# A change to a kernel

A Trainium2 kernel in raw Bass. Each change is traced through the code before it is run; then its result is given, and at the end why.

## The inputs

From the reference program:

~~~python
D_MODEL = 2048
BATCH = 1
SEQ = 256
DEPTH = 1
N_DN_HEADS = 8
DN_HEAD_DIM = 128
DN_WIDTH = N_DN_HEADS * DN_HEAD_DIM
N_FOURIER_GROUPS = 8
FOURIER_GROUP_DIM = 128
FOURIER_WIDTH = N_FOURIER_GROUPS * FOURIER_GROUP_DIM
CONV_WIDTH = 5
CHUNK = 64
D_FF = 4 * D_MODEL
N_BRANCHES = 2
EPS = 1e-6
SPLIT_SIZES = (DN_WIDTH, DN_WIDTH, DN_WIDTH, DN_WIDTH, FOURIER_WIDTH, 4 * N_DN_HEADS, N_BRANCHES * D_MODEL)
IN_WIDTH = int(sum(SPLIT_SIZES))
SPLIT_POINTS = tuple(int(s) for s in np.cumsum(SPLIT_SIZES)[:-1])
N_MEM = 256
BRANCH_W = 1024
N_BRANCH = 3
CHUNK_2 = 128
SG_GROUPS = 8
SG_GROUP_W = BRANCH_W // SG_GROUPS
SSM_GROUP_W = 16
SSM_GROUPS = BRANCH_W // SSM_GROUP_W
SSM_STATE = 64
XA_HEADS = 4
XA_HEAD_DIM = BRANCH_W // XA_HEADS
N_IN = 7 * BRANCH_W + N_BRANCH * D_MODEL
DT_MIN = 1e-3
DT_MAX = 1e-1
EIG_CLIP = 1e-4
_drawn_inputs = setup_inputs
def setup_inputs(seed=0):
    out = dict(first_inputs(seed))
    for name, value in second_inputs(seed + 1).items():
        if name != "x":
            out[name + "_2"] = value
    return out
def setup_inputs(seed=0):
    import zlib
    import numpy as np
    out = dict(_drawn_inputs(seed))
    spreads = {}
    factors = {'g_mix': 3.306,
     'g_dn_head': 6.559,
     'mem_norm_g_2': 8.0,
     'sg_ln_g_2': 30.955,
     'sg_ln_b_2': 200.0,
     'ssm_a_re_2': 64.0,
     'ssm_a_im_2': 24.024,
     'ssm_log_dt_2': 27.656,
     'ssm_b_re_2': 33.912,
     'ssm_b_im_2': 34.272,
     'ssm_c_re_2': 32.52,
     'ssm_c_im_2': 34.688,
     'glu_w_2': 25.193,
     'glu_b_2': 200.0,
     'g_mlp': 8.0,
     'sg_b_2': 5.139,
     'ssm_d_2': 3.3}
    for name, (base, spread) in spreads.items():
        noise = np.random.default_rng([zlib.crc32(name.encode()), seed]).standard_normal(out[name].shape)
        drawn = base * np.exp(spread * noise) if base else spread * noise
        out[name] = __import__('jax').numpy.asarray(drawn.astype(out[name].dtype))
    for name, factor in factors.items():
        out[name] = (out[name] * factor).astype(out[name].dtype)
    return out
~~~

## The kernel

This version passes the check below. Parts that the changes do not touch are left out, as marked.

~~~python
from contextlib import ExitStack
import numpy as np
import concourse.bass as bass
from concourse import mybir
F32 = mybir.dt.float32
F32R = mybir.dt.float32r
ALU = mybir.AluOpType
ACT = mybir.ActivationFunctionType
AX = mybir.AxisListType
P = 128
T = 256
NT = T // P
D = 2048
KD = D // P
W = 1024
KW = W // P
HD = 128
NW = 512
KU = 4
# ... lines 20 to 23 left out
EARLY = 2
EPS = 1e-6
NPIECE = 8
# ... lines 27 to 32 left out
    add = lambda name, n0, n1, units, by: c.extend((name, n, units, by) for n in range(n0, n1))
# ... lines 34 to 61 left out
CHUNKS = weight_chunks()
INDEX = {(c[0], c[1]): i for i, c in enumerate(CHUNKS)}
# ... lines 64 to 68 left out
def emptied(i, by):
    return EMPTIED[2 * i + (by == "dve")]
def end(name, n):
    return FIRST[INDEX[(name, n)] + 1]
# ... lines 73 to 121 left out
def schedule():
    s = {}
    put_at = lambda place, *step: s.setdefault(place, []).append(step)
    put = lambda slot, *step: put_at(2 * slot + 1, *step)
    f = end("w_f", 1)
    for part in range(4):
# ... lines 128 to 142 left out
        at = end("w_v", half)
# ... lines 144 to 151 left out
    at = 2 * end("w_gate_a", 3) - 1
    for part, place in enumerate((0, 2, 4, 6)):
        put_at(at + place, "heads_norm", part)
    for j in range(4):
        put_at(at + 8 + 2 * j, "heads_in", j)
    put(end("w_dn_up", 0), "load_x")
    for n in range(4):
        if n:
            put_at(0 if n == 1 else 2 * n - 3, "x_in", n)
# ... lines 161 to 168 stand in the diff
    put_at(8, "tables")
# ... lines 170 to 184 stand in the diff
            at = 2 * end("w_mlp_up", 2 * p + j) + 1
# ... lines 186 to 198 stand in the diff
    put(end("xa_wv", 1) + 4, "ssm_small", 1)
    for part in range(2, 11):
        put_at(2 * end("xa_wk", 1) - 2 + 2 * part, "ssm_small", part)
# ... lines 202 to 207 left out
        for part, place in enumerate((0, 2, 3, 5)):
# ... lines 209 to 213 left out
    for part in range(3):
# ... lines 215 to 246 left out
        self.count = 0
    def done(self, *names):
        self.count += 1
        for n in names:
            self.new[n] = (self.key, self.count)
        return 1
    def engine_of(self, name):
        return self.old[name][0] if self.old else "act"
    def at(self, *names):
        marks = [self.old[n] if self.old else ("act", 1) for n in names]
        assert len({key for key, _ in marks}) == 1, names
        return max(value for _, value in marks)
# ... lines 259 to 261 left out
KB = 1024
def build(nc, t_in, out, old, new):
    with ExitStack() as ctx:
        sem = lambda n: ctx.enter_context(nc.semaphore(n))
        base = -(-nc.sbuf_base // 64) * 64
        ctx.enter_context(nc.sbuf_tensor("arena", [P, 52984], F32))
        top = [0]
        def at(name, off, shape, dt=F32):
            return nc.alloc_sbuf_tensor_at(name, shape, dt, offset=base + off)
        def take(name, shape, dt=F32):
            n = int(np.prod(shape[1:])) * (2 if dt == mybir.dt.bfloat16 else 4)
            off = top[0]
            top[0] += -(-n // 64) * 64
            return at(name, off, shape, dt)
        raw = take("raw", [P, RAW, UE])
        w_lo = at("w_lo", 0, [P, RAW, UE], F32R)
# ... lines 278 to 283 stand in the diff
            b_hi.append(take(f"b{i}_hi", [P, KW, T], F32R))
            b_lo.append(take(f"b{i}_lo", [P, KW, T], F32R))
        b_raw = [at(f"b{i}_raw", bb + (16 * i + 8) * KB, [P, KW, T]) for i in range(2)]
        small = take("small", [P, NSMALL - 768])
        levels = take("levels", [P, 768], mybir.dt.bfloat16)
        ts = take("ts", [P, 2, NW])
# ... lines 290 to 293 left out
        cols = {}
# ... lines 295 to 334 left out
        x_rows = region("x_rows", 16, [P, NT, D])
        hidden = region("hidden", 0, [P, NT, W])
        mem_rows = region("mem_rows", 8, [P, D])
        m_hi = region("m_hi", 32, [P, KD, T], F32R)
        m_lo = region("m_lo", 48, [P, KD, T], F32R)
        m_raw = region("m_raw", 48, [P, KD, T])
        stage_b = at("stage_b", bb, [P, 4, NW])
        gain = at("gain", bb + 8 * KB, [P, D])
# ... lines 343 to 373 left out
        acc = ctx.enter_context(nc.psum_tensor("acc", [P, 2, NT, NW], F32))
        banks = ctx.enter_context(nc.psum_tensor("banks", [P, 4, NW], F32))
        spilled = nc.dram_tensor("spilled", [len(SPILLS), NT, P, NW], F32).ap()
        act_done, dve_done, pool_done, pe_done = (sem(f"{e}_done") for e in ("act", "dve", "pool", "pe"))
        done = {"act": act_done, "dve": dve_done, "pool": pool_done, "pe": pe_done}
        landed = [sem(f"landed{i}") for i in range(RAW)]
        hi_split, lo_split = sem("hi_split"), sem("lo_split")
        early_hi, early_lo = sem("early_hi"), sem("early_lo")
        quarter_landed = [sem(f"quarter_landed{k}") for k in range(KU)]
        pe_used = sem("pe_used")
        act_emptied, dve_emptied = sem("act_emptied"), sem("dve_emptied")
        spill_stored = [sem(f"spill_stored{i}") for i in range(RAW)]
        out_stored = sem("out_stored")
        loaded = {n: sem(f"loaded_{n}") for n in (
            "x_0", "x_1", "x_2", "x_3", "small", "rest", "w_sc", "level", "dft", "z", "gate0", "gate1", "x2", "mem", "g_final", "c",
            "u", "b_in", "av", "au", "ag", "ln_gb", "w_sg", "km", "vm", "xq", "xg",
            "glu_b", "bg", "post_g")}
# ... lines 391 to 398 left out
        def wide(ap, m):
            return ap.unsqueeze(2).broadcast_to([ap.shape[0], ap.shape[1], m])
# ... lines 401 to 422 left out
        def a_dst(kt, t):
# ... lines 424 to 426 left out
        def wide_jobs(rows, dst, mode, gains=None, ts_=range(NT), kts=KD):
            return [(rows_src(rows, t, kt), dst(kt, t), mode, gains and wide(gains[:, kt:kt + 4], P))
                    for kt in range(0, kts, 4) for t in ts_]
        RMS = {"x": 80, "mlp": 82, "pre": 84, "mem": 86, "final": 88, "out": 90}
        rms = lambda tag, t: st_[:, RMS[tag] + t:RMS[tag] + t + 1]
        pre_gain = st_[:, 124:140]
        A_FREE = {"heads": end("w_gate_a", 3), "mlp": end("w_dn_up", 3), "pre": end("w_mlp_up", 2 * NPIECE - 1)}
        JOBS = {
            "x": wide_jobs(x_rows, a_dst, "gain", cols["g_mix"]),
            "heads": [((lambda t, kt: lambda q: heads[:, t, kt + q, :])(t, kt), a_dst(kt, t), "gain",
                       cols["g_head"].unsqueeze(2).broadcast_to([P, 4, P]))
# ... lines 438 to 444 stand in the diff
                    a_dst(kt, t), "plain", None) for t in range(NT) for kt in (0, 4)],
# ... lines 446 to 451 stand in the diff
                return lambda k: (b_hi[k // KW][:, k % KW, :], b_lo[k // KW][:, k % KW, :])
            if name in ("w_fourier", "w_branch0"):
# ... lines 454 to 456 left out
            if name.startswith("w_mlp_down"):
# ... lines 458 to 461 left out
            first = KW if name == "w_branch1" else 0
# ... lines 463 to 479 left out
        def _(sp):
# ... lines 481 to 499 left out
            def load_gate(k):
                m = "w_gate_f" if k < 4 else "w_gate_a"
                if k < 2:
                    for n in (2, 3):
                        for t in range(NT):
                            sp.wait_ge(spill_stored[(2 * n + t) % RAW], spills_until("w_gate_a", n, t))
                elif k < 6:
                    sp.wait_ge(dve_emptied, emptied(INDEX[("w_fourier", k - 2)], "dve"))
                else:
                    sp.wait_ge(dve_done, me.at(f"w_dn_up{k - 6}.y"))
                load_spilled(gate_in[:, k % 2], m, k % 4, loaded[f"gate{k % 2}"])
            def load_x():
                sp.wait_ge(act_done, me.at("heads.hi"))
                sp.wait_ge(dve_done, me.at("heads.lo"))
                load(x_rows[:, :, :], t_in["x"].rearrange("t p n -> p t n"), loaded["x2"])
            def load_mem(t):
                if t == 0:
                    sp.wait_ge(pe_done, me.at("y.T"))
                else:
                    sp.wait_ge(dve_done, me.at("mem0.T"))
                    sp.wait_ge(dve_done, me.at("mem0.inv"))
                load(mem_rows[:, :], t_in["mem"][t], loaded["mem"])
            def load_g_final():
# ... lines 523 to 533 stand in the diff
                    sp.wait_ge(spill_stored[2 + t], spills_until("xa_wk", 1, t))
                load(b_in[:, :, :, :], t_in["b_in"], loaded["b_in"])
            def load_av():
                sp.wait_ge(pe_done, me.at("ssm16.y"))
                sp.wait_ge(dve_done, me.at("ssm15.DVE"))
                sp.wait_ge(pool_done, me.at("ssm15.POOL"))
# ... lines 540 to 543 left out
            def load_vm():
                sp.wait_ge(pe_done, me.at("km.T"))
                load_rows(vm, "xa_wv", loaded["vm"])
            def load_xq():
                sp.wait_ge(dve_done, me.at("sg.gated"))
                load_rows(xq_rows, "w2_xq", loaded["xq"])
            def load_xg():
                sp.wait_ge(act_done, me.at("xa3.out"))
                sp.wait_ge(pe_done, me.at("xa3.score"))
# ... lines 553 to 571 left out
            def store(i):
                k = SPILL_OF[i]
                for t in range(NT):
                    sp.wait_ge(act_emptied, emptied(i, "act") - NT + t + 1)
                    b = (NT * k + t) % RAW
                    src = stage_b if CHUNKS[i][0].startswith("xa_w") else stage
# ... lines 578 to 617 left out
        def _(act):
# ... lines 619 to 621 left out
            def split(n):
                act.wait_ge(landed[n % RAW], 16 * (n // RAW + (n % RAW > 0)))
                if n >= HIGH:
                    act.wait_ge(pe_used, n - HIGH + 1)
                act.activation(w_hi[:, n % HIGH, :], raw[:, n % RAW, :], ACT.Copy)\
                   .then_inc(hi_split, 1)
            def quarter(n, k):
                c = slice(k * NW, (k + 1) * NW)
                act.wait_ge(landed[n] if n else quarter_landed[k], 16)
                act.activation(w_hi[:, n, c], raw[:, n, c], ACT.Copy).then_inc(early_hi, 1)
            def job(tag, j):
                src, dst, mode, g = JOBS[tag][j]
                if mode == "plain":
                    act.wait_ge(pe_done, me.at(f"{tag}.{j}.T"))
                    act.activation(dst[0], four(bank_of(tag, j)), ACT.Copy)\
                        .then_inc(act_done, me.done(f"{tag}.{j}.hi", f"{tag}.hi"))
                    return
                k = ts_turn[0] % 2
                ts_turn[0] += 1
                act.wait_ge(dve_done, me.at(f"{tag}.{j}.tmp"))
                act.activation(dst[0], four(ts[:, k, :]), ACT.Copy)\
                    .then_inc(act_done, me.done(f"{tag}.{j}.hi", f"{tag}.hi"))
# ... lines 644 to 650 stand in the diff
                    .then_inc(act_done, me.done(f"hidden{p}.{j}.{t}.hi", f"hidden{p}.{j}.hi"))
            def mem_hi(t, n):
# ... lines 653 to 665 stand in the diff
                    quarter(n, 3)
            def heads_in(j):
                act.wait_ge(pe_used, A_FREE["heads"])
                job("heads", j)
# ... lines 670 to 673 left out
            def empty(i):
                name, n, _, by = CHUNKS[i]
                if by != "act":
                    return
                act.wait_ge(pe_used, FIRST[i + 1])
                norm = "x" if i <= INDEX[("w_gate_a", 3)] else "mlp" if name == "w_mlp_up" else \
                    "mem" if name.startswith("xa_w") else "pre"
                if n == 0:
# ... lines 682 to 684 left out
                    elif name == "w2_bx":
                        act.wait_ge(dve_done, me.at("pre.scale"))
                for t in range(NT):
                    src, func = acc[:, i % 2, t, :], ACT.Copy
                    if name == "w_f":
                        dst = f_rows[:, t, n * NW:(n + 1) * NW]
                    elif name in ("w_q", "w_k", "w_v"):
                        dst = qkv[:, ("w_q", "w_k", "w_v").index(name), t, :]
                        if n == 1 and name == "w_q" and t == 0:
                            act.wait_ge(pe_done, me.at("scan0.3.out.PE"))
                            act.wait_ge(dve_done, me.at("scan0.3.out.DVE"))
# ... lines 696 to 702 stand in the diff
                        if k >= RAW:
                            act.wait_ge(spill_stored[k % RAW], 16 * (k // RAW))
                    act.activation(dst, src, func, scale=rms(norm, t)).then_inc(act_emptied, 1)
            def tables():
                act.wait_ge(loaded["rest"], 16)
                act.wait_ge(loaded["w_sc"], 16)
                act.activation(flat(w_sc_hi[:, :, :]), w_sc[:, :], ACT.Copy).then_inc(act_done, me.done("w_sc.hi"))
                act.wait_ge(loaded["level"], 16)
                act.activation(levels[:, :], level_in[:, :], ACT.Copy).then_inc(act_done, me.done("levels"))
            def xo_in(j):
                act.wait_ge(pe_used, end("w2_gate2", 3))
# ... lines 714 to 758 left out
            def conv_silu(half, x):
# ... lines 760 to 762 left out
                dst = (qT, kT, convT)[x]
# ... lines 764 to 774 left out
            def conv_back(half, x):
                for t in range(NT):
                    act.wait_ge(pe_done, me.at(f"v{half}.T{t}"))
                    for c in range(2):
                        rs = slice(64 * c, 64 * c + 64)
                        act.activation(v_mix[rs, (t + c) % 2], four(bank_of(f"v{half}", t)[rs, :]), ACT.Copy)\
                            .then_inc(act_done, me.done(f"v{half}.rows{t}"))
# ... lines 782 to 793 left out
            def solve_y(half, n):
                for t in range(NT):
                    act.wait_ge(pe_done, me.at(f"solve{half}{t}{n}.Y"))
                    act.activation(per_chunk(t)[AXT], bank_of(f"solveY{half}{t}{n}", 0), ACT.Copy)\
                        .then_inc(act_done, me.done(f"solve{half}{t}{n}.Yc"))
            def scan_new(half, st):
                act.wait_ge(pe_done, me.at(f"scan{half}.{st}.new"))
                act.activation(v_new, bank_of(f"scanN{half}{st}", 0), ACT.Copy)\
                    .then_inc(act_done, me.done(f"scan{half}.{st}.vnew"))
            def ssm_small(part):
                T_ = lambda i: ssm_t[:, i, :]
                if part == 0:
                    act.wait_ge(act_done, me.at("pre.hi"))
                    act.activation(T_(0), cols["log_dt"], ACT.Exp).then_inc(act_done, me.done("ssm.dt"))
                if part == 1:
                    act.wait_ge(dve_done, me.at("ssm.ab"))
                    act.activation(T_(4), T_(1), ACT.Exp).then_inc(act_done, me.done())
                    act.activation(T_(5), T_(1), ACT.Tanh, scale=0.5).then_inc(act_done, me.done())
# ... lines 812 to 825 left out
            def gelu_turn():
# ... lines 827 to 829 left out
                act.activation(b_hi[1][:, :, :], uT[:, :, :], ACT.Copy).then_inc(act_done, me.done("gelu.hi"))
# ... lines 831 to 853 left out
            def glu_rest():
                act.wait_ge(dve_emptied, emptied(INDEX[("glu_w", 1)], "dve"))
                act.activation(flat(glu[:, :, :]), flat(glu[:, :, :]), ACT.Sigmoid)\
                    .then_inc(act_done, me.done("glu.sig"))
            steps = {"tables": tables, "scalars": scalars, "decays": decays, "fourier": fourier, "conv_in": conv_in, "conv_silu": conv_silu, "conv_root": conv_root,
                     "conv_back": conv_back, "decay": decay, "turn": turn, "solve_y": solve_y,
# ... lines 860 to 867 stand in the diff
                     "pre_root": lambda: root("pre", RMS["pre"], NT),
                     "hidden_square": hidden_square,
                     "ssm_small": ssm_small, "ssm_u": ssm_u, "ssm": ssm,
                     "sg_norm": lambda part: root("sgn", 64, NT) if part == 0 else None,
                     "sg_in": lambda j: job("sg", j), "gelu_turn": gelu_turn,
# ... lines 873 to 889 left out
        def _(pool):
# ... lines 891 to 1006 left out
        def _(dve):
# ... lines 1008 to 1014 left out
            def quarter(n, k):
                c = slice(k * NW, (k + 1) * NW)
                dve.wait_ge(early_hi, KU * n + k + 1)
                dve.tensor_tensor(w_lo[:, n, c], raw[:, n, c], w_hi[:, n, c].bitcast(F32), ALU.subtract)\
                    .then_inc(early_lo, 1)
            def job(tag, j, part=None):
                src, dst, mode, g = JOBS[tag][j]
                if mode == "plain":
                    dve.wait_ge(act_done, me.at(f"{tag}.{j}.hi"))
                    dve.tensor_tensor(dst[1], four(bank_of(tag, j)), dst[0].bitcast(F32), ALU.subtract)\
                        .then_inc(dve_done, me.done(f"{tag}.{j}.lo", f"{tag}.lo"))
                    return
                k = ts_turn[0] % 2
                if part != "lo":
                    ts_turn[0] += 1
                else:
                    k = j % 2
                if mode == "gain" and part != "lo":
                    if ts_user[k]:
                        dve.wait_ge(act_done, me.at(f"{ts_user[k]}.hi"))
                        if part == "tmp":
                            dve.wait_ge(dve_done, me.at(f"{ts_user[k]}.lo"))
                    dve.wait_ge(pe_done, me.at(f"{tag}.{j}.T"))
                    dve.tensor_tensor(four(ts[:, k, :]), four(bank_of(tag, j)), g, ALU.mult)\
                        .then_inc(dve_done, me.done(f"{tag}.{j}.tmp"))
                if part == "tmp":
                    return
                dve.wait_ge(act_done, me.at(f"{tag}.{j}.hi"))
                if mode == "gain":
                    dve.wait_ge(dve_done, me.here())
# ... lines 1045 to 1061 stand in the diff
                dve.tensor_tensor(lo, turned_rows, hi.bitcast(F32), ALU.subtract)\
                    .then_inc(dve_done, me.done(f"hidden{p}.{j}.lo"))
            def heads_in(j):
                dve.wait_ge(pe_used, A_FREE["heads"])
                job("heads", j)
            def stats_in(rows, n, base=0):
                for t, r in enumerate(rows):
                    o = base + 24 * t + 6 * n
                    dve.bn_stats(st_[:, o:o + 6], r[:, n * NW:(n + 1) * NW]).then_inc(dve_done, me.done())
# ... lines 1071 to 1087 left out
                dve.reciprocal(st_[:, out_:out_ + n], st_[:, out_:out_ + n]).then_inc(dve_done, me.done(tag + ".inv"))
            def rows_in(tag, n):
                if tag == "x":
# ... lines 1091 to 1106 stand in the diff
                    job(tag, 2 * n, "lo")
                    job(tag, 2 * n + 1, "lo")
# ... lines 1109 to 1115 stand in the diff
                job("x", 2 * n + 1, "tmp")
# ... lines 1117 to 1148 stand in the diff
                dve.wait_ge(dve_done, me.here())
                for n in (2 * h, 2 * h + 1):
                    o = 24 * t + 6 * n
                    dve.bn_stats(st_[:, o:o + 6], x_rows[:, t, n * NW:(n + 1) * NW]).then_inc(dve_done, me.done())
            def final_root():
                inverse("final", NT, 4, RMS["final"])
            def pre_root():
                inverse("pre", NT, 4, RMS["pre"])
                dve.wait_ge(act_done, me.at("pre.rinv"))
                c, f = RMS["pre"], RMS["final"]
                dve.tensor_tensor(st_[:, c:c + NT], st_[:, c:c + NT], st_[:, f:f + NT], ALU.mult)\
                    .then_inc(dve_done, me.done("pre.scale"))
            def empty(i):
                name, n, _, by = CHUNKS[i]
                if by != "dve":
                    return
                dve.wait_ge(pe_used, FIRST[i + 1])
                if name[:10] == "w_mlp_down" or name == "w_o":
                    dve.wait_ge(dve_emptied, emptied(i, "dve") - NT)
                cs = slice(n * NW, (n + 1) * NW)
                for t in range(NT):
                    src = acc[:, i % 2, t, :]
                    if name in ("w_fourier", "w_dn_up"):
# ... lines 1172 to 1174 left out
                        dst = y_rows[:, t, cs] if k < 4 else gate_in[:, k % 2, t, :]
# ... lines 1176 to 1388 left out
            def heads_norm(part):
                rows = lambda x: x[:, :, :, :].rearrange("p t h c -> p (t h) c")
# ... lines 1391 to 1605 left out
            def sg_norm(part):
                rows = [av[:, t, :] for t in range(NT)]
# ... lines 1608 to 1662 left out
            def xa_gate():
                dve.wait_ge(act_done, me.at("xa3.out"))
                dve.wait_ge(loaded["xg"], 32)
                dve.tensor_tensor(xqT[:, :, :].rearrange("p (h t) c -> p h t c", t=NT), xqT[:, :, :].rearrange("p (h t) c -> p h t c", t=NT),
                    xg_rows[:, :, :].rearrange("p t (h c) -> p h t c", h=4), ALU.mult)\
                    .then_inc(dve_done, me.done("xo.rows"))
            def xo_in(j):
                dve.wait_ge(pe_used, end("w2_gate2", 3))
# ... lines 1671 to 1678 left out
            def glu_gate():
                dve.wait_ge(dve_done, me.here())
                dve.wait_ge(loaded["bg"], 32)
                dve.tensor_tensor(flat(glu[:, :, :]), flat(glu[:, :, :]), flat(bg_rows[:, :, :]), ALU.mult)\
                    .then_inc(dve_done, me.done("glu.rows"))
            def tables():
                dve.wait_ge(loaded["rest"], 16)
                dve.tensor_tensor(pre_gain, cols["g_final"], cols["pre_g"], ALU.mult).then_inc(dve_done, me.done())
                dve.wait_ge(act_done, me.at("w_sc.hi"))
                dve.tensor_tensor(flat(w_sc_lo[:, :, :]), w_sc[:, :], flat(w_sc_hi[:, :, :]).bitcast(F32), ALU.subtract)\
                    .then_inc(dve_done, me.done("w_sc.lo"))
            steps = {"tables": tables, "scalars": scalars, "fourier": fourier, "conv_in": conv_in,
                     "conv_norm": conv_norm, "conv_root": conv_root, "key_rows": key_rows, "decay": decay, "turn": turn, "solve_x": solve_x,
# ... lines 1692 to 1699 stand in the diff
                     "final_root": final_root, "final_scale": final_scale, "pre_root": pre_root,
                     "hidden_turn": hidden_turn, "hidden_lo": hidden_lo,
                     "ssm_small": ssm_small, "ssm": ssm, "sg_norm": sg_norm, "sg_mix": sg_mix,
                     "sg_in": lambda j: job("sg", j), "gelu_turn": gelu_turn, "xa_score": xa_score,
                     "xa_gate": xa_gate, "xo_in": xo_in, "glu_rest": glu_rest, "glu_gate": glu_gate,
                     "glu_in": lambda j: job("glu", j)}
# ... lines 1706 to 1716 left out
            for t in range(NT):
                src = acc[:, last % 2, t, :]
                if t == 0:
                    dve.wait_ge(pe_done, me.at("last.t0"))
                else:
                    dve.wait_ge(pe_used, UNITS)
# ... lines 1723 to 1734 left out
        def _(pe):
# ... lines 1736 to 1747 left out
            def operand_ready(name, u):
# ... lines 1749 to 1758 left out
                if tag:
                    pe.wait_ge(act_done, me.at(f"{tag}.hi"))
                    pe.wait_ge(dve_done, me.at(f"{tag}.lo"))
            def unit(n, part):
                i = CHUNK_AT[n]
                name, col, units, _ = CHUNKS[i]
# ... lines 1765 to 1767 left out
                if u == 0 and part == 0:
                    if i >= 2:
                        by = CHUNKS[i - 2][3]
                        pe.wait_ge(act_emptied if by == "act" else dve_emptied,
                                   emptied(i - 2, by))
                if part == 0 and n >= EARLY:
                    pe.wait_ge(lo_split, n + 1 - EARLY)
                op = operand(name)
                ks = range(part * KU // 2, (part + 1) * KU // 2)
                order = [(k, t) for k in ks for t in range(NT)]
                if n < EARLY:
                    order = [(k, t) for t in range(NT) for k in ks]
                if n == UNITS - 1:
                    order = [(k, part) for k in range(KU)]
# ... lines 1782 to 1789 stand in the diff
                    tk = slice(t * P, (t + 1) * P)
# ... lines 1791 to 1797 stand in the diff
                if part == 1:
                    ins.then_inc(pe_used, 1)
            def job(tag, j):
                src, _, mode, _ = JOBS[tag][j]
                b = take_bank(tag, j, f"{tag}.{j}." + ("lo" if mode == "plain" else "tmp"))
                for q in range(4):
                    ins = pe.transpose(b[:, q * P:(q + 1) * P], src(q), ident)
                ins.then_inc(pe_done, me.done(f"{tag}.{j}.T", f"{tag}.T"))
            def x_in(n):
                pe.wait_ge(loaded[f"x_{n}"], 16)
                job("x", 2 * n)
                job("x", 2 * n + 1)
            def y_in(n):
                pe.wait_ge(dve_done, me.at(f"w_dn_up{n}.y"))
# ... lines 1812 to 1824 stand in the diff
                job("merge", 2 * n + 1)
            def heads_in(j):
                pe.wait_ge(dve_done, me.at("heads.rows"))
                job("heads", j)
# ... lines 1829 to 1831 left out
            def xo_in(j):
                pe.wait_ge(dve_done, me.at("xo.rows"))
                job("xo", j)
            def glu_in(j):
                pe.wait_ge(dve_done, me.at("glu.rows"))
                job("glu", j)
            def scalars(part):
                if part == 0:
                    pe.wait_ge(loaded["rest"], 16)
                    pe.wait_ge(act_done, me.at("w_sc.hi"))
                    pe.wait_ge(dve_done, me.at("w_sc.lo"))
# ... lines 1843 to 2092 left out
                pe.wait_ge(loaded["xq"], 32)
                turned("xq", lambda t, k: xq_rows[:, t, k * P:(k + 1) * P])
            steps = {"scalars": scalars, "decays": decays, "fourier": fourier, "conv_in": conv_in, "conv_norm": conv_norm,
# ... lines 2096 to 2102 stand in the diff
                     "merge_in": merge_in}
            pe.wait_ge(loaded["small"], 16)
            x_in(0)
# ... lines 2106 to 2181 left out
    for _ in range(2):
# ... lines 2183 to 2186 left out
~~~

## The check

Each version is built for the chip and then run in the instruction-level simulator with its race detector on. The run must end, and the outputs must be finite and agree with the reference within bounds. A version can fail by a data race, a semaphore race, a deadlock, NaN or inf, wrong values, a read of memory that it has not written, or a refusal by the build. The simulator fills memory that was never written with NaN and refuses most reads of bytes that still belong to an earlier tile.

## Change 1, to the kernel above

~~~diff
--- before.py
+++ after.py
@@ -161,8 +161,21 @@
         if n >= EARLY:
             put_at(2 * n - 4, "x_scaled", n)
         put_at(2 * end("w_dn_up", n) + 2, "y_in", n)
-        put(end("w_o", n), "mlp_in", n)
-        put_at(2 * end(f"w_mlp_down{NPIECE - 1}", n) + 2, "pre_in", n)
+        at = 2 * end("w_o", n) + 1
+        put_at(at, "mlp_in", n)
+        if n < 3:
+            for part in range(4):
+                put_at(at + 1 + part, "turn_rows", "mlp", n, part, 4)
+            put_at(at + 5, "turn_gain", "mlp", n)
+            put_at(at + 6, "turn_hi", "mlp", n)
+            put_at(at + 7, "turn_lo", "mlp", n)
+        put_at(2 * end(f"w_mlp_down{NPIECE - 1}", n) + 2, "pre_stats", n)
+        at = 2 * end(f"w_mlp_down{NPIECE - 1}", 0) + 3 + 8 * n
+        for part in range(8):
+            put_at(at + part, "turn_rows", "pre", n, part, 2)
+        put_at(at + 9, "turn_gain", "pre", n)
+        put_at(at + 10, "turn_hi", "pre", n)
+        put_at(at + 12, "turn_lo", "pre", n)
         put_at(2 * end("w_branch1", n) + 2, "merge_in", n)
     put_at(7, "x_stats")
     put_at(8, "x_root")
@@ -170,15 +183,16 @@
     f = end("w_dn_up", 3)
     put(f + 1, "load_mem", 0)
     for t in range(NT):
-        e = end("w_mlp_up", 3 + 2 * t)
+        e = end("w_mlp_up", 3 + 4 * t)
         for part in range(16):
             put_at(2 * e + 9 + part, "mem_turn", t, part)
         for n in range(4):
-            put_at(2 * e + 14 + 4 * n, "mem_gain", t, n)
-            put_at(2 * e + 15 + 4 * n, "mem_hi", t, n)
-            put_at(2 * e + 17 + 4 * n, "mem_lo", t, n)
-        put(e + 15, "mem_root", t)
-    put(end("w_mlp_up", 3) + 16, "load_mem", 1)
+            put_at(2 * e + 10 + 4 * n, "mem_stats", t, n)
+            put_at(2 * e + 26 + 4 * n, "mem_gain", t, n)
+            put_at(2 * e + 27 + 4 * n, "mem_hi", t, n)
+            put_at(2 * e + 29 + 4 * n, "mem_lo", t, n)
+        put(e + 12, "mem_root", t)
+    put(end("w_mlp_up", 3) + 20, "load_mem", 1)
     put(end("w_o", 3) + 1, "mlp_root")
     for p in range(NPIECE):
         for j in range(2):
@@ -186,13 +200,13 @@
             for part in range(8):
                 put_at(at + part, "hidden_turn", p, j, part)
             for t in range(NT):
-                put_at(at + 5 + 4 * t, "hidden_square", p, j, t)
-                put_at(at + 7 + 4 * t, "hidden_lo", p, j, t)
+                put_at(at + 9 + t, "hidden_square", p, j, t)
+                put_at(at + 11 + 2 * t, "hidden_lo", p, j, t)
     a = end(f"w_mlp_down{NPIECE - 1}", 3)
     put(a + 1, "final_root")
     for k in range(4):
-        put(a + 2 + k, "final_scale", k)
-    put(a + 6, "pre_root")
+        put(a + 11 + k, "final_scale", k)
+    put(a + 15, "pre_root")
     p = NPIECE - 1
     put(end(f"w_mlp_down{p}", 2) - 2, "load_g_final")
     put(end("xa_wv", 1) + 2, "ssm_small", 0)
@@ -278,6 +292,7 @@
         w_hi = take("w_hi", [P, HIGH, UE], F32R)
         a_hi = take("a_hi", [P, KD, T], F32R)
         a_lo = take("a_lo", [P, KD, T], F32R)
+        a_raw = at("a_raw", top[0] - 16 * KB, [P, KD, T])
         bb = top[0]
         b_hi, b_lo = [], []
         for i in range(2):
@@ -438,7 +453,6 @@
                       for t in range(NT) for kt in (0, 4)],
             "y": wide_jobs(y_rows, b_dst, "plain"),
             "mlp": wide_jobs(x_rows, a_dst, "gain", cols["g_mlp"]),
-            "pre": wide_jobs(x_rows, a_dst, "gain", pre_gain),
             "sg": wide_jobs(av, b_dst, "plain", kts=KW),
             "glu": wide_jobs(glu, lambda kt, t: a_dst(KW + kt, t), "plain", kts=KW),
             "xo": [((lambda t, kt: lambda q: xqT[:, 2 * ((kt + q) // 2) + t, (q % 2) * P:(q % 2 + 1) * P])(t, kt),
@@ -446,6 +460,8 @@
             "merge": wide_jobs(y_rows, b_dst, "plain"),
         }
         mem_piece = lambda t, n: [x[:, 4 * n:4 * n + 4, t * P:(t + 1) * P] for x in (m_raw, m_hi, m_lo)]
+        a_piece = lambda t, n: [x[:, 4 * n:4 * n + 4, t * P:(t + 1) * P] for x in (a_raw, a_hi, a_lo)]
+        TURN_GAIN = {"mlp": cols["g_mlp"], "pre": pre_gain}
         piece = lambda p, j, t: [x[p % 2][:, 4 * j:4 * j + 4, t * P:(t + 1) * P] for x in (b_raw, b_hi, b_lo)]
         def operand(name):
             if name in ("w_o", "w_out"):
@@ -523,11 +539,11 @@
                 sp.wait_ge(pe_used, end(f"w_mlp_down{NPIECE - 2}", 3))
                 load(gain[:, :], t_in["g_final"], loaded["g_final"])
             def load_c():
-                sp.wait_ge(pe_done, me.at("pre.T"))
+                sp.wait_ge(dve_done, me.at("pre.T"))
                 load(c_in[:, 0], t_in["c_re"], loaded["c"])
                 load(c_in[:, 1], t_in["c_im"], loaded["c"])
             def load_u():
-                sp.wait_ge(pe_done, me.at("pre.T"))
+                sp.wait_ge(dve_done, me.at("pre.T"))
                 load_rows(u_rows, "w2_bx", loaded["u"])
             def load_b():
                 for t in range(NT):
@@ -644,7 +660,7 @@
                 ts_user[k] = f"{tag}.{j}"
             def hidden_square(p, j, t):
                 turned_rows, hi, _ = piece(p, j, t)
-                act.wait_ge(dve_done, me.at(f"hidden{p}.{j}.{t}.T"))
+                act.wait_ge(dve_done, me.at(f"hidden{p}.{j}.T"))
                 act.activation(turned_rows, turned_rows, ACT.Square).then_inc(act_done, me.done())
                 act.wait_ge(act_done, me.here())
                 act.activation(hi, turned_rows, ACT.Copy)\
@@ -653,13 +669,21 @@
                 turned_rows, hi, _ = mem_piece(t, n)
                 act.wait_ge(dve_done, me.at(f"mem{t}.{n}.gain"))
                 act.activation(hi, turned_rows, ACT.Copy).then_inc(act_done, me.done(f"mem{t}.{n}.hi", f"mem{t}.hi"))
+            def turn_hi(tag, n):
+                act.wait_ge(pe_used, A_FREE[tag])
+                for t in range(NT):
+                    turned_rows, hi, _ = a_piece(t, n)
+                    act.wait_ge(dve_done, me.at(f"{tag}.{2 * n + t}.gain"))
+                    act.activation(hi, turned_rows, ACT.Copy)\
+                        .then_inc(act_done, me.done(f"{tag}.{2 * n + t}.hi", f"{tag}.hi"))
             def rows_in(tag, n):
                 if tag in A_FREE:
                     act.wait_ge(pe_used, A_FREE[tag])
                 if tag == "x" and n < EARLY:
                     quarter(n, 0)
+                job(tag, 2 * n)
+                if tag == "x" and n < EARLY:
                     quarter(n, 1)
-                job(tag, 2 * n)
                 job(tag, 2 * n + 1)
                 if tag == "x" and n < EARLY:
                     quarter(n, 2)
@@ -696,7 +720,7 @@
                     elif name == "w_mlp_up":
                         dst, func = hidden[:, t, (n % 2) * NW:(n % 2 + 1) * NW], ACT.Relu
                         if n >= 2 and t == 0:
-                            act.wait_ge(dve_done, me.at(f"hidden{n // 2 - 1}.{n % 2}.1.T"))
+                            act.wait_ge(dve_done, me.at(f"hidden{n // 2 - 1}.{n % 2}.T"))
                     else:
                         k, func = NT * SPILL_OF[i] + t, SPILLED[name]
                         dst = (stage_b if name.startswith("xa_w") else stage)[:, k % RAW, :]
@@ -860,8 +884,8 @@
                      "scan_new": scan_new, "heads_norm": lambda part: root("heads", 64, 16) if part == 1 else None,
                      "heads_in": heads_in,
                      "x_in": lambda n: rows_in("x", n), "y_in": lambda n: rows_in("y", n),
-                     "mlp_in": lambda n: rows_in("mlp", n), "pre_in": lambda n: rows_in("pre", n),
-                     "merge_in": lambda n: rows_in("merge", n), "mem_hi": mem_hi,
+                     "mlp_in": lambda n: rows_in("mlp", n) if n == 3 else None,
+                     "merge_in": lambda n: rows_in("merge", n), "mem_hi": mem_hi, "turn_hi": turn_hi,
                      "x_root": lambda: root("x", RMS["x"], NT), "mlp_root": lambda: root("mlp", RMS["mlp"], NT),
                      "mem_root": lambda t: root(f"mem{t}", RMS["mem"] + t, 1),
                      "final_root": lambda: root("final", RMS["final"], NT),
@@ -1045,17 +1069,57 @@
                 dve.tensor_tensor(dst[1], four(ts[:, k, :]), dst[0].bitcast(F32), ALU.subtract)\
                     .then_inc(dve_done, me.done(f"{tag}.{j}.lo", f"{tag}.lo"))
                 ts_user[k] = f"{tag}.{j}"
+            def turn_strips(rows, raw_rows, first, count, done_as):
+                for o in range(first, first + count):
+                    strip, d = o // 4, o % 4
+                    at, to = slice(32 * strip, 32 * strip + 32), slice(32 * d, 32 * d + 32)
+                    src = rows[at].rearrange("p t (k d i) -> p d t k i", d=4, i=32)[:, d]
+                    dst = raw_rows[to].rearrange("p k (t c) -> p t k c", t=NT)[:, :, :, at]
+                    dve.transpose(dst, src).then_inc(dve_done, me.done(*done_as))
             def hidden_turn(p, j, part):
-                t, strip = part // 4, part % 4
                 if part == 0:
                     dve.wait_ge(act_emptied, emptied(INDEX[("w_mlp_up", 2 * p + j)], "act"))
                     if p == 0 and j == 0:
                         dve.wait_ge(pe_done, me.at("y.T"))
-                at = slice(32 * strip, 32 * strip + 32)
-                rows = hidden[at, t, j * NW:(j + 1) * NW].rearrange("p (g d i) -> p d g i", d=4, i=32)
-                for d in range(4):
-                    out = b_raw[p % 2][32 * d:32 * d + 32, 4 * j:4 * j + 4, t * P + 32 * strip:t * P + 32 * strip + 32]
-                    dve.transpose(out, rows[:, d]).then_inc(dve_done, me.done(f"hidden{p}.{j}.{t}.T"))
+                turn_strips(hidden[:, :, j * NW:(j + 1) * NW], b_raw[p % 2][:, 4 * j:4 * j + 4, :], 2 * part, 2,
+                            (f"hidden{p}.{j}.T",))
+            def turn_rows(tag, n, part, count):
+                if part == 0:
+                    name = "w_o" if tag == "mlp" else f"w_mlp_down{NPIECE - 1}"
+                    dve.wait_ge(dve_emptied, emptied(INDEX[(name, n)], "dve"))
+                    dve.wait_ge(pe_used, A_FREE[tag])
+                turn_strips(x_rows[:, :, n * NW:(n + 1) * NW], a_raw[:, 4 * n:4 * n + 4, :], count * part, count,
+                            (f"{tag}.{n}.T", f"{tag}.T"))
+            def turn_gain(tag, n):
+                dve.wait_ge(dve_done, me.at(f"{tag}.{n}.T"))
+                for t in range(NT):
+                    turned_rows, _, _ = a_piece(t, n)
+                    dve.tensor_tensor(turned_rows, turned_rows, wide(TURN_GAIN[tag][:, 4 * n:4 * n + 4], P), ALU.mult)\
+                        .then_inc(dve_done, me.done(f"{tag}.{2 * n + t}.gain"))
+            def turn_lo(tag, n):
+                for t in range(NT):
+                    turned_rows, hi, lo = a_piece(t, n)
+                    dve.wait_ge(act_done, me.at(f"{tag}.{2 * n + t}.hi"))
+                    dve.tensor_tensor(lo, turned_rows, hi.bitcast(F32), ALU.subtract)\
+                        .then_inc(dve_done, me.done(f"{tag}.{2 * n + t}.lo", f"{tag}.lo"))
+            def mem_turn(t, part):
+                if part == 0:
+                    dve.wait_ge(loaded["mem"], 16 * (t + 1))
+                strip, d = part // 4, part % 4
+                at, to = slice(32 * strip, 32 * strip + 32), slice(32 * d, 32 * d + 32)
+                src = mem_rows[at, :].rearrange("p (k d i) -> p d k i", d=4, i=32)[:, d]
+                dst = m_raw[to, :, t * P + 32 * strip:t * P + 32 * strip + 32]
+                dve.transpose(dst, src).then_inc(dve_done, me.done(f"mem{t}.T"))
+            def mem_gain(t, n):
+                turned_rows, _, _ = mem_piece(t, n)
+                dve.wait_ge(dve_done, me.at(f"mem{t}.T"))
+                dve.tensor_tensor(turned_rows, turned_rows, wide(cols["mem_g"][:, 4 * n:4 * n + 4], P), ALU.mult)\
+                    .then_inc(dve_done, me.done(f"mem{t}.{n}.gain"))
+            def mem_lo(t, n):
+                turned_rows, hi, lo = mem_piece(t, n)
+                dve.wait_ge(act_done, me.at(f"mem{t}.{n}.hi"))
+                dve.tensor_tensor(lo, turned_rows, hi.bitcast(F32), ALU.subtract)\
+                    .then_inc(dve_done, me.done(f"mem{t}.lo"))
             def hidden_lo(p, j, t):
                 turned_rows, hi, lo = piece(p, j, t)
                 dve.wait_ge(act_done, me.at(f"hidden{p}.{j}.{t}.hi"))
@@ -1091,16 +1155,14 @@
                     dve.wait_ge(loaded[f"x_{n}"], 16)
                 elif tag == "mlp":
                     dve.wait_ge(dve_emptied, emptied(INDEX[("w_o", n)], "dve"))
-                elif tag == "pre":
-                    dve.wait_ge(dve_emptied, emptied(INDEX[(f"w_mlp_down{NPIECE - 1}", n)], "dve"))
                 if tag in A_FREE:
                     dve.wait_ge(pe_used, A_FREE[tag])
                 if tag == "x" and n < EARLY:
                     x_scaled(n)
                     quarter(n, 0)
                     job(tag, 2 * n, "lo")
+                    quarter(n, 1)
                     job(tag, 2 * n + 1, "lo")
-                    quarter(n, 1)
                     quarter(n, 2)
                     quarter(n, 3)
                 elif tag == "x":
@@ -1109,7 +1171,7 @@
                 else:
                     job(tag, 2 * n)
                     job(tag, 2 * n + 1)
-                if tag in ("mlp", "pre"):
+                if tag == "mlp":
                     stats_in([x_rows[:, t, :] for t in range(NT)], n)
             def x_scaled(n):
                 job("x", 2 * n, "tmp")
@@ -1117,32 +1179,19 @@
             def x_stats():
                 for n in range(KU):
                     stats_in([x_rows[:, t, :] for t in range(NT)], n)
-            def mem_turn(t, part):
-                n, strip = part // 4, part % 4
-                if part == 0:
-                    dve.wait_ge(loaded["mem"], 16 * (t + 1))
-                at = slice(32 * strip, 32 * strip + 32)
-                rows = mem_rows[at, n * NW:(n + 1) * NW].rearrange("p (g d i) -> p d g i", d=4, i=32)
-                for d in range(4):
-                    out = m_raw[32 * d:32 * d + 32, 4 * n:4 * n + 4, t * P + 32 * strip:t * P + 32 * strip + 32]
-                    dve.transpose(out, rows[:, d]).then_inc(dve_done, me.done(f"mem{t}.{n}.T", f"mem{t}.T"))
-            def mem_gain(t, n):
-                turned_rows, _, _ = mem_piece(t, n)
-                stats_in([mem_rows[:, :]], n, 96)
-                dve.wait_ge(dve_done, me.at(f"mem{t}.{n}.T"))
-                dve.tensor_tensor(turned_rows, turned_rows, wide(cols["mem_g"][:, 4 * n:4 * n + 4], P), ALU.mult)\
-                    .then_inc(dve_done, me.done(f"mem{t}.{n}.gain"))
-            def mem_lo(t, n):
-                turned_rows, hi, lo = mem_piece(t, n)
-                dve.wait_ge(act_done, me.at(f"mem{t}.{n}.hi"))
-                dve.tensor_tensor(lo, turned_rows, hi.bitcast(F32), ALU.subtract)\
-                    .then_inc(dve_done, me.done(f"mem{t}.lo"))
+            def mlp_in(n):
+                if n == 3:
+                    rows_in("mlp", n)
+                else:
+                    stats_in([x_rows[:, t, :] for t in range(NT)], n)
+            def pre_stats(n):
+                stats_in([x_rows[:, t, :] for t in range(NT)], n)
             def final_scale(k):
                 t, h = k // 2, k % 2
                 if k == 0:
                     dve.wait_ge(act_done, me.at("final.rinv"))
                     dve.wait_ge(loaded["g_final"], 16)
-                    dve.wait_ge(pe_done, me.at("pre.T"))
+                    dve.wait_ge(dve_done, me.at("pre.T"))
                 c = slice(h * W, (h + 1) * W)
                 dve.scalar_tensor_tensor(x_rows[:, t, c], x_rows[:, t, c], rms("final", t), gain[:, c], ALU.mult, ALU.mult)\
                     .then_inc(dve_done, me.done())
@@ -1692,8 +1741,11 @@
                      "scan_in": scan_in, "scan_out": scan_out, "heads_norm": heads_norm, "heads_in": heads_in,
                      "x_in": lambda n: rows_in("x", n), "y_in": lambda n: rows_in("y", n), "x_stats": x_stats,
                      "x_scaled": x_scaled,
-                     "mlp_in": lambda n: rows_in("mlp", n), "pre_in": lambda n: rows_in("pre", n),
-                     "merge_in": lambda n: rows_in("merge", n), "mem_turn": mem_turn, "mem_gain": mem_gain, "mem_lo": mem_lo,
+                     "mlp_in": mlp_in, "pre_stats": pre_stats,
+                     "turn_rows": turn_rows, "turn_gain": turn_gain, "turn_lo": turn_lo,
+                     "merge_in": lambda n: rows_in("merge", n),
+                     "mem_turn": mem_turn, "mem_stats": lambda t, n: stats_in([mem_rows[:, :]], n, 96),
+                     "mem_gain": mem_gain, "mem_lo": mem_lo,
                      "x_root": lambda: inverse("x", NT, 4, RMS["x"]),
                      "mlp_root": lambda: inverse("mlp", NT, 4, RMS["mlp"]),
                      "mem_root": lambda t: inverse(f"mem{t}", 1, 4, RMS["mem"] + t, 96),
@@ -1782,8 +1834,7 @@
                 for k, t in order:
                     if n < EARLY:
                         pe.wait_ge(act_done, me.at(f"x.{2 * u + t}.hi"))
-                        pe.wait_ge(dve_done, me.at(f"x.{2 * u + t}.lo"))
-                        pe.wait_ge(early_lo, KU * n + k + 1)
+                        pe.wait_ge(early_hi, KU * n + k + 1)
                     hi, lo = op(KU * u + k)
                     wh = w_hi[:, n % HIGH, k * NW:(k + 1) * NW]
                     wl = w_lo[:, n % RAW, k * NW:(k + 1) * NW]
@@ -1791,7 +1842,11 @@
                     o = acc[:, i % 2, t, :]
                     first, last = u == 0 and k == 0, u == units - 1 and k == KU - 1
                     pe.matmul(o, hi[:, tk], wh, start=first, stop=False)
+                    if n < EARLY:
+                        pe.wait_ge(early_lo, KU * n + k + 1)
                     pe.matmul(o, hi[:, tk], wl, start=False, stop=False)
+                    if n < EARLY:
+                        pe.wait_ge(dve_done, me.at(f"x.{2 * u + t}.lo"))
                     ins = pe.matmul(o, lo[:, tk], wh, start=False, stop=last)
                 if n == UNITS - 1 and part == 0:
                     ins.then_inc(pe_done, me.done("last.t0"))
@@ -1812,13 +1867,11 @@
                 job("y", 2 * n)
                 job("y", 2 * n + 1)
             def mlp_in(n):
+                if n < 3:
+                    return
                 pe.wait_ge(dve_emptied, emptied(INDEX[("w_o", n)], "dve"))
                 job("mlp", 2 * n)
                 job("mlp", 2 * n + 1)
-            def pre_in(n):
-                pe.wait_ge(dve_emptied, emptied(INDEX[(f"w_mlp_down{NPIECE - 1}", n)], "dve"))
-                job("pre", 2 * n)
-                job("pre", 2 * n + 1)
             def merge_in(n):
                 pe.wait_ge(dve_done, me.at(f"w_branch1{n}.y"))
                 job("merge", 2 * n)
@@ -2096,7 +2149,7 @@
                      "conv_back": conv_back, "key_rows": key_rows, "gram": gram, "decay": decay, "turn": turn,
                      "solve_y": solve_y, "solve_x": solve_x, "scan_in": scan_in, "scan_new": scan_new,
                      "scan_out": scan_out,
-                     "heads_in": heads_in, "x_in": x_in, "y_in": y_in, "mlp_in": mlp_in, "pre_in": pre_in,
+                     "heads_in": heads_in, "x_in": x_in, "y_in": y_in, "mlp_in": mlp_in,
                      "ssm_u": ssm_u, "ssm": ssm, "sg_mix": sg_mix,
                      "sg_in": sg_in, "xa_k": xa_k, "xa_q": xa_q, "xa_score": xa_score, "xa_prob": xa_prob,
                      "xa_out": xa_out, "xo_in": xo_in, "glu_rest": glu_rest, "glu_in": glu_in,
~~~

### Trace

1. Hunks in order, with what each touches.
 - Schedule: `mlp_in` stays at `2*end("w_o", n)+1`. `turn_rows`, `turn_gain`, `turn_hi` and `turn_lo` are added for mlp n<3 and for pre n=0..3. `pre_in` becomes `pre_stats`.
 - mem steps move, with `mem_stats` split off. hidden, `final_scale` and `pre_root` steps move later.
 - `a_raw` is a new view 16 KiB below `top[0]`. `JOBS["pre"]` goes; `a_piece` and `TURN_GAIN` arrive.
 - SP: `load_c` and `load_u` wait on DVE's `pre.T`.
 - ACT: `hidden_square` and the w_mlp_up empty wait on `hidden{p}.{j}.T`; `turn_hi` is new; the early quarters are reordered.
 - DVE: `turn_strips` and the turn steps are new. `rows_in` loses its pre branch. `mlp_in` and `pre_stats` are new.
 - PE: early waits are split between the three matmuls, and PE transposes for mlp n<3 and for pre are removed.

2. Is `a_raw` in bounds, and what does it alias? `a_hi` and `a_lo` are each 16*256*4 = 16 KiB per partition, so `top[0] - 16*KB` is exactly `a_lo`. `turn_lo` writes `a_lo` from `a_raw` at the same elements and in the same shape, an in-place subtract. `turn_hi` reads it first, and `turn_lo` waits for `{tag}.{2n+t}.hi`. No space is added. This closes.

3. Is `a_lo` free for the first turn? `turn_rows` part 0 waits `pe_used >= A_FREE[tag]`. For mlp this is `end("w_dn_up", 3)`, and w_o takes the b operands. For pre it is the end of the last w_mlp_up chunk, and w_mlp_down reads b pieces. Closed by that wait.

4. Do the strips cover the block? In mlp, count=4 over parts 0..3 gives o=0..15; in pre, count=2 over parts 0..7 gives o=0..15. At o=0, strip 0 and d=0: source partitions 0:32, columns 128k+i; destination partitions 0:32, columns t*128+0..31. At o=6: strip 1, d=2, source 32:64 and columns 128k+64+i to destination partitions 64:96, columns t*128+32..63. At o=15: strip 3, d=3. Row 32*strip+c of column 128k+32d+i lands at partition 32d+i, column t*128+32*strip+c, which is correct. The operand is a 32x32-block SBUF-to-SBUF DVE transpose, a path the Trainium skill's VectorE page gives. Source and destination shapes are both [32, 2, 4, 32].

5. Do gain, hi and lo name their writers? `turn_gain` waits `{tag}.{n}.T`, whose recorded count is the last strip. It writes `.gain` for 2n+t. `turn_hi` waits each `.gain`; `turn_lo` waits each `.hi`. Mlp n=2 ends 7 places after its `at`, ahead of the n=3 job when w_o has four units per column chunk. `mlp.hi` and `mlp.lo` then carry the later count. This closes.

6. Early matmuls: hi*wh needs `x.hi` and `early_hi`; hi*wl follows the `early_lo` wait; lo*wh follows the `x.lo` wait. Every operand still has its wait. ACT order is quarter 0, job, quarter 1, job; DVE order is quarter 0, lo, quarter 1, lo. `early_hi` and `early_lo` count in the same k order. This closes.

7. mem: `mem_turn` part 0 at 2e+9 waits `loaded["mem"]`, and `mem_stats` begins at 2e+10, ending at 2e+22 before `mem_root` at 2e+25. The DMA write is ordered. The gain at 2e+26 follows the last turn at 2e+24 and waits `mem{t}.T`.

8. Who orders the statistics of `x_rows`? The old DVE `rows_in` had `dve.wait_ge(dve_emptied, emptied(INDEX[("w_o", n)], "dve"))` before `stats_in`, and the pre counterpart. The new `mlp_in` for n=0,1,2 is only `stats_in([x_rows[:, t, :] for t in range(NT)], n)`. `stats_in` has no wait of its own: it goes straight to `dve.bn_stats(...)`. The wait in `turn_rows` part 0 is at `at + 1`, one slot after `mlp_in` at `at`.

9. Does another wait stand in for it? For w_o chunk i, `empty` writes `x_rows` and increments `dve_emptied`; its own wait is `emptied(i, "dve") - NT`, two increments short, covering only earlier chunks. For n=0 the needed value is `emptied(i)`, and nothing printed between the write and `bn_stats` reaches it. PE waits for chunk i's emptying only at chunk i+2, so a split wait through ACT or PE cannot carry it yet. The removed gain job also carried an order through PE's `T`, and that has gone too. The DVE loop placing `empty` is left out; the printed steps show no such wait.

10. Does queue order suffice? The Trainium skill's VectorE page says the DRAIN does not make a same-engine read after write safe, and that a tail of the preceding write was measured stale without a semaphore. The code follows this elsewhere: `final_scale` puts `dve.wait_ge(dve_done, me.here())` between its write of `x_rows` and `bn_stats`. So the t=1 write and its `bn_stats` read form an unordered pair.

11. `pre_stats` has the same shape. With E = 2*end(w_mlp_down7, 0) and two units per chunk, stats for n=0 are at E+2 and the wait in `turn_rows` is at E+3. For n=1, stats are at E+6 and the wait is at E+11. For n=3, stats are at E+14 and the wait is at E+27. All four reads precede the wait naming their writer.

12. `final_scale` at 2a+23 = E+35 follows the last pre turn at E+34 and waits `pre.T`; closed. `ssm_small(0)` waits ACT's own `pre.hi`, whose last increment is now at E+37 = 2a+25. If xa_wv directly follows, at four units per chunk, it ends at a+8 and this wait sits at 2a+21, ahead of the increment: a possible ACT hang. The xa chunk order is left out, so this stays open.

13. Ranking: the unguarded `bn_stats` reads occur on every schedule and start at w_o chunk 0, long before the possible ssm hang. The forecast is a data race on `x_rows` between DVE's emptying writes and its statistics reads.

Verdict before the run: it fails with a data race (chance of passing: 17 in 100).

### Result

The version failed with a data race.

~~~text
RaceCondition: Single-core race (core 0)
READ(x_rows_96) without proper synchronization with prior op WRITE(x_rows_96) which is DVE instruction #475, but this READ is only synchronized with DVE instructions through #472.
Prior Instruction I-4724 : DVE TensorTensor wait:S[loaded_x2]>=16 out=[dt.float32@x_rows_96_set:[[4096, 128], [1, 512]]] in=[dt.float32@x_rows_96_set:[[4096, 128], [1, 512]], dt.float32@acc_set:[[2048, 128], [1, 512]]] op=AluOpType.add  update:S[dve_emptied]++1
Current Instruction I-4728 : DVE BNStats out=[dt.float32@stats_65_set:[[144, 128], [1, 6]]] in=[dt.float32@x_rows_96_set:[[4096, 128], [1, 512]]]  update:S[dve_done]++1
~~~

## Trying a fix

Steps 8 to 10 found this fault: DVE `BNStats` I-4728 reads `x_rows_96` after `TensorTensor` I-4724, instruction #475, updates it, while synchronization reaches only #472. The new `mlp_in` dropped the `dve_emptied` wait. Step 11's `pre_stats` has the same slip; step 12's ACT hang is likely too.

~~~diff
--- before.py
+++ after.py
@@ -210,6 +210,6 @@
     p = NPIECE - 1
     put(end(f"w_mlp_down{p}", 2) - 2, "load_g_final")
-    put(end("xa_wv", 1) + 2, "ssm_small", 0)
-    put(end("xa_wv", 1) + 4, "ssm_small", 1)
+    put(max(end("xa_wv", 1) + 2, a + 13), "ssm_small", 0)
+    put(max(end("xa_wv", 1) + 4, a + 15), "ssm_small", 1)
     for part in range(2, 11):
         put_at(2 * end("xa_wk", 1) - 2 + 2 * part, "ssm_small", part)
@@ -1184,6 +1184,8 @@
                     rows_in("mlp", n)
                 else:
+                    dve.wait_ge(dve_emptied, emptied(INDEX[("w_o", n)], "dve"))
                     stats_in([x_rows[:, t, :] for t in range(NT)], n)
             def pre_stats(n):
+                dve.wait_ge(dve_emptied, emptied(INDEX[(f"w_mlp_down{NPIECE - 1}", n)], "dve"))
                 stats_in([x_rows[:, t, :] for t in range(NT)], n)
             def final_scale(k):
~~~

Both statistics steps now wait for the two emptying increments of their own chunk, exactly the old targets, so no new count or space arises. `ssm_small` 0 moves no earlier than place 2a+27, after the last `turn_hi` at 2a+25, and part 1 stays before part 2 if `xa_wk` follows `xa_wv`. The remaining risk is a second fault in the moved steps: left-out aliases, or a load waiting for the later `pre.T`. Chance of passing: 62 in 100.

The patched version passed the check.

The run confirms that the patched version, with both `dve_emptied` waits and the later `ssm_small` places, passes; it was not run on a chip. The waits cure the race and leave the new turns in place. The two changed `ssm_small` lines rest on a guess at the left-out `xa` chunk order, and no run tested them alone, so neither their need nor the hang is proven.

## Why change 1 failed

The deciding rule is the checker's, shown by the message: a DVE read after a DVE write of the same bytes needs a wait or an explicit drain. Before the change, `rows_in` held the `dve_emptied` wait ahead of `stats_in` for both `mlp` and `pre`.

The Trainium skill's VectorE page agrees, yet says one intervening DVE op also removed the measured stale read. With NT=2, at least one DVE op lies between each chunk's write and its read, so harm on a chip is unclear.

The trace in hindsight. The forecast of a data race was right. Steps 8 and 9 decided it: `stats_in` without a wait, the first covering wait at `at + 1`, and the emptying's own wait two increments short.

The result settles the read after write on `x_rows`. Step 11's slots recount correctly: E+2 before E+3, E+6 before E+11, E+14 before E+27; the first run stopped before showing them.

Step 12's second fault rested on left-out chunk order. Its slots hold: `ssm_small` at 2a+21 if `xa_wv` comes first, the last `pre.hi` at 2a+25. The patched version keeps that wait and places it at 2a+27 or later, so it avoids such a hang; the hang itself was not run. Steps 3 and 9 also leaned on unprinted lines.

To carry over. When a step is split so that a reader moves out from under a shared wait, check that each part still waits for the writer's own count or for something ordered after it, and that the wait relied on is not scheduled after the read, even on one engine.
